# A change to a kernel

A Trainium2 kernel in raw Bass. Each change is traced through the code before it is run; then its result is given, and at the end why.

## The inputs

From the reference program:

~~~python
D_MODEL = 1024
BATCH = 1
SEQ = 128
DEPTH = 2
DEC_BATCH = 1
DEC_SEQ = 512
PAST_LEN = 128
GRID_W = 64
N_BRANCH = 4
BRANCH_W = 256
CONV_W = 3
GQA_HEADS = 4
GQA_KV_HEADS = 2
GQA_GROUP = GQA_HEADS // GQA_KV_HEADS
GQA_HEAD_DIM = 64
RET_HEADS = 4
RET_KEY_DIM = 64
RET_VAL_DIM = 64
RET_CHUNK = 128
DIFF_HEADS = 4
DIFF_HEAD_DIM = 32
Q_BLOCK = 128
ROPE_THETA = 10000.0
EPS = 1e-6
GQA_Q_W = GQA_HEADS * GQA_HEAD_DIM
GQA_KV_W = GQA_KV_HEADS * GQA_HEAD_DIM
RET_QK_W = RET_HEADS * RET_KEY_DIM
RET_V_W = RET_HEADS * RET_VAL_DIM
DIFF_QK_W = DIFF_HEADS * 2 * DIFF_HEAD_DIM
DIFF_V_W = DIFF_HEADS * 2 * DIFF_HEAD_DIM
IN_WIDTHS = (
    BRANCH_W, BRANCH_W, BRANCH_W, BRANCH_W,
    GQA_Q_W, GQA_KV_W, GQA_KV_W, BRANCH_W,
    RET_QK_W, RET_QK_W, RET_V_W, BRANCH_W,
    DIFF_QK_W, DIFF_QK_W, DIFF_V_W, BRANCH_W,
)
IN_W = sum(IN_WIDTHS)
kernel_name = "hybrid_prefix_diffusion_step"
~~~

The reference program's inputs, by name, type and shape:

~~~text
x_prompt: float32 [1, 128, 1024]
x_sample: float32 [1, 512, 1024]
cache_gqa_k: float32 [1, 2, 128, 2, 64]
cache_gqa_v: float32 [1, 2, 128, 2, 64]
cache_diff_k: float32 [1, 2, 128, 4, 2, 32]
cache_diff_v: float32 [1, 2, 128, 4, 64]
state_ret: float32 [1, 2, 2, 4, 64, 64]
c: float32 [1, 1024]
c_ctx: float32 [1024]
w_ada: float32 [2, 1024, 3072]
b_ada: float32 [2, 3072]
norm_gain: float32 [2, 1024]
w_in: float32 [2, 1024, 3840]
conv_w: float32 [2, 3, 256]
gqa_q_gain: float32 [2, 64]
gqa_k_gain: float32 [2, 64]
ret_decay: float32 [2, 2, 4]
diff_lambda: float32 [2, 4, 32]
diff_norm_gain: float32 [2, 64]
w_branch: float32 [2, 4, 256, 1024]
w_mgate: float32 [2, 1024, 4096]
w_out: float32 [2, 1024, 1024]
final_gain: float32 [1024]
~~~

## The kernel

This version passes the check below. Parts that the changes do not touch are left out, as marked.

~~~python
import math
from contextlib import ExitStack
import concourse.bass as bass
import concourse.mybir as mybir
from concourse.alu_op_type import AluOpType as ALU
ACT = mybir.ActivationFunctionType
AX = mybir.AxisListType
F32 = mybir.dt.float32
F32R = mybir.dt.float32r
P = 128
DM = 1024
KT = DM // P
DEPTH = 2
NT = 5
TOK = NT * P
HALF = TOK // 2
GRID_W = 64
RAW = 2
EARLY = 6
EARLY_SLOTS = [2, 3, 4, 5, 1]
CW = 256
WARM_ADA, WARM_TURN = 1, 2
WK = KT + 2
EPS = 1e-6
KEYS = 5 * P
CTX_KEYS = 5
O_SCALE = 2.0 ** -30
LAMBDA_INIT = [0.8 - 0.6 * math.exp(-0.3 * l) for l in range(DEPTH)]
A_BG, A_CG, A_IN, A_GATE = 0, 256, 512, 768
B_Q, B_KV, B_GATE = 1024, 1280, 1536
C_Q, C_K, C_V, C_GATE = 1792, 2048, 2304, 2560
D_Q, D_K, D_V, D_GATE = 2816, 3072, 3328, 3584
R_GAIN, R_BADA, R_CONV, R_CTX, R_C, R_END = 0, 16, 64, 76, 84, 92
C_ID, C_ONE, C_RF, C_GF, C_RB, C_GB, C_POS, C_HALF, C_END = 0, 128, 256, 384, 512, 640, 768, 772, 780
ROPE_B, ROPE_D = 4 * 2 * 64, 4 * 2 * 32
class Step:
    def __init__(self, kind, l=0, br="", t=0, h=0, n=0, kt=0, what="", part=0, comps=(), src="", col=0, branch=None,
                 c=0, blk=0, half=0, j=0, pi=0, dest="", b=0, k=0, q=0, of=None):
        self.of = of
        self.kind, self.l, self.br, self.t, self.h, self.n, self.kt = kind, l, br, t, h, n, kt
        self.what, self.part, self.comps, self.src, self.col, self.branch = what, part, comps, src, col, branch
        self.c, self.blk, self.half, self.j, self.pi, self.dest, self.b, self.k, self.q = c, blk, half, j, pi, dest, b, k, q
def spread(main, side):
    out, at = [], 0
    for i, m in enumerate(main):
        out += m
        upto = (i + 1) * len(side) // len(main)
        for s in side[at:upto]:
            out += s
        at = upto
    return out
def staged(rows):
    n = max(g for g, _, _ in rows) + 1
    out = [[] for _ in range(n)]
    for g, _, steps in sorted(rows, key=lambda r: (r[0], r[1])):
        out[g] += steps
    return out
def key_groups(l, br):
    rows = []
    for i, kt in enumerate([0, CTX_KEYS, 1, 2, 3, 4]):
        rows.append((i, 5, [Step("cat", l=l, br=br, what="k", kt=kt)]))
        rows.append((i + 1, 0, [Step("turn", l=l, br=br, what="k", kt=kt)]))
    return staged(rows)
def query_groups(l, br):
    rows = []
# ... lines 66 to 91 left out
                rows.append((e + 2, 3, [Step("oturn", l=l, br=br, t=t)]))
                rows.append((e + 3, 11, [Step("onorm", l=l, br=br, t=t, part=0)]))
                rows.append((e + 5, 11, [Step("onorm", l=l, br=br, t=t, part=1)]))
                rows.append((e + 7, 3, [Step("yturn", l=l, br=br, t=t)]))
    return staged(rows)
def retention_groups(l):
    rows = []
    for t in range(NT):
        rows.append((2 * t, 5, [Step("kdecay", l=l, t=t)]))
        rows.append((2 * t + 2, 0, [Step("delta", l=l, t=t)]))
    for i in range(3):
        rows.append((2 * NT + 2 + i, 9 * (i > 0), [Step("scan", l=l, part=i)]))
    g = 2 * NT
    for t in range(NT):
        rows.append((g, 6, [Step("qdecay", l=l, t=t)]))
        rows.append((g + 2, 3, [Step("rturn", l=l, t=t)]))
        rows.append((g + 4, 2, [Step("rscore", l=l, t=t)]))
        rows.append((g + 6, 1, [Step("rout", l=l, t=t)]))
        rows.append((g + 9, 0, [Step("oturn", l=l, br="C", t=t)]))
        rows.append((g + 9, 7, [Step("onorm", l=l, br="C", t=t, part=0)]))
        rows.append((g + 10, 8, [Step("onorm", l=l, br="C", t=t, part=1)]))
        rows.append((g + 12, 4, [Step("yturn", l=l, br="C", t=t)]))
        g += 4
    return staged(rows)
def make_plan():
    plan = []
    n_chunk = [0]
    def chunk(l, src, col, branch=None):
        c = Step("load", l=l, n=n_chunk[0], src=src, col=col, branch=branch)
        n_chunk[0] += 1
        return c
    def pieces(c):
        return [Step("split", l=c.l, n=c.n, part=i, of=c) for i in range(4 if c.branch is None else 5)]
# ... lines 125 to 128 left out
        def ysplits(br):
            return [Step("ysplit", l=l, br=br, half=h) for h in range(2)]
        def tok(src, col, dest):
            c = chunk(l, src, col)
            return c, [[Step("ztok", l=l, n=c.n, t=t, dest=dest)] for t in range(NT)]
# ... lines 134 to 148 left out
        def feat(col, dest):
            c = chunk(l, "w_in", col)
            return c, [[Step("zfeat", l=l, n=c.n, blk=b, half=h, dest=dest)] for b in range(2) for h in range(2)]
        def gates(i, pi, q):
            c = chunk(l, "w_mgate", i * DM + q * CW, branch=i)
            return c, [[Step("gate", l=l, n=c.n, blk=b, half=h),
                        Step("branch", l=l, n=c.n, blk=b, half=h, j=2 * q + b, pi=pi)]
                       for b in range(2) for h in range(2)]
# ... lines 157 to 168 left out
        def units(ch):
            out = []
            for c, us in ch:
                for k, u in enumerate(us):
                    out += [[("chunk", c, 2, 1)] * (k == 0) + [Step("pass", l=l, n=c.n, q=0, of=u[0])], [Step("pass", l=l, n=c.n, q=1, of=u[0])], u]
            return out
        def pair(two):
            (ck, _), (cq, _) = two
            k, q = units(two[:1]), units(two[1:])
            k[0][0], q[0] = ("chunk", ck, 1, 1), q[0][1:]
            q[9] = [("chunk", cq, 1, 1)] + q[9]
            kt, qt = ([sum(x[3 * t:3 * t + 3], []) for t in range(NT)] for x in (k, q))
            out = [kt[0]]
            for t in range(NT - 1):
                out += [kt[t + 1], qt[t]]
            return out + [qt[NT - 1]]
# ... lines 185 to 187 left out
            def quarter(j):
                return [Step("adat", l=0, c=4 + j, part=j % 2), *[Step("warm", part=WARM_TURN)] * (j == 2), Step("scales", l=0, part=j), Step("hquarter", l=0, part=j)]
# ... lines 190 to 317 left out
            due = [(at, s) for at, s in due if at > passes]
    assert not later and not due
    return number(out)
def number(plan):
    n = dict.fromkeys(("big", "big_act", "out", "bk", "tg", "tp", "hturn", "to", "sc", "maps", "exps", "rscore",
                       "adat", "adav", "adas", "pieces", "raw", "pow", "es", "head", "comb", "cat", "hstat", "ysplit", "msplit", "mod",
                       "square", "qturn", "kdecay", "qdecay", "ada", "asplit", "vec", "bkd", "kturn", "bturn"), 0)
    raw_total = [0] * EARLY
    chunk_used, first_piece = {}, {}
    pieces_of, es_turn, head_to, qslot_sc, last_big = {}, {}, {}, {}, {}
    raws, comb_of, v_tiles, z_tiles = {}, {}, {}, {}
    for s in plan:
        k = s.kind
        s.before = dict(n)
# ... lines 332 to 403 left out
        if k in ("turn", "pt", "hturn", "rturn") and not (k == "turn" and s.br == "B" and s.what == "q"):
            s.tp = n["tp"]
            s.tp_h = n["hturn"]
            s.tp_k = n["kturn"]
            n["tp"] += 1
            n["kturn"] += k == "turn" and s.what == "k"
        if k == "hturn":
            s.of = s
            n["hturn"] += 1
        if k in ("pv", "oturn", "yturn", "delta", "rout", "adat") or (k == "turn" and s.br == "B" and s.what == "q"):
            s.to = n["to"]
            n["to"] += 1
        if k in ("map", "rscore"):
# ... lines 417 to 478 left out
            if k in ("hstat", "vec"):
                n[k] += 1
        if k == "adat":
            s.rows_need = n["bkd"] - 1 + s.part
        if k in ("ysplit", "adat"):
            n[k] += 1
        if k in ("msplit", "kdecay", "qdecay", "square"):
            n[k] += 1
    o_last, fm_last = {}, 0
    outs = {(s.l, s.t): s.big + 1 for s in plan if s.kind == "out"}
    for s in plan:
        if s.kind == "square":
            s.of.squared = s.before["square"]
# ... lines 492 to 514 left out
def build(nc, t_in, t_out, x_mid, gate_rows):
    plan = make_plan()
    ctx = ExitStack()
    with ctx:
        def sb(name, shape, dt=F32):
            return ctx.enter_context(nc.sbuf_tensor(name, shape, dt))
        def bank(name, cols=512):
            return ctx.enter_context(nc.psum_tensor(name, [P, cols], F32))
        def sem(name):
            return ctx.enter_context(nc.semaphore(name))
# ... lines 525 to 530 left out
        za = sb("za", [P, NT, 512])
# ... lines 532 to 540 left out
        gy = sb("gy", [P, 2, TOK])
        tg = sb("tg", [P, 2, HALF])
        ra = sb("ra", [P, 512])
        rb = sb("rb", [P, 512])
        o_s = sb("o_s", [P, 2, 256])
        cst = sb("cst", [P, 256])
        small = sb("small", [P, C_END - C_HALF])
        mask = sb("mask", [P, DEPTH, 4, P])
        rope_b = sb("rope_b", [P, 4, 2, 64])
        rope_d = sb("rope_d", [P, 4, 2, 32])
        cols = sb("cols", [P, R_END])
        cond_w = sb("cond_w", [P, 2 * KT + 32])
        mod = sb("mod", [P, DEPTH, 24, 2])
        gs = sb("gs", [P, KT, 2])
        qk_gain = sb("qk_gain", [P, DEPTH, 2, 64])
        d_gain = sb("d_gain", [P, DEPTH, 64])
        neg_lam = sb("neg_lam", [P, DEPTH])
        lg = sb("lg", [P, DEPTH, 2, 4])
        dq = sb("dq", [P, DEPTH, 4, 2])
        dk = sb("dk", [P, DEPTH, 4, 2])
        cd = sb("cd", [P, DEPTH, 4])
        kc = sb("kc", [P, 256])
        st = sb("st", [P, 8])
        rs = sb("rs", [P, 8])
        ssum = sb("ssum", [P, NT])
# ... lines 566 to 568 left out
        e_sum = sb("e_sum", [P, 8])
        e_inv = sb("e_inv", [P, 2, 4, 2])
        ratio = sb("ratio", [P, 4])
        ident, ones = cst[:, 0:P], cst[:, P:2 * P]
        E, PT, CAT = 0, 4 * TOK, 6 * TOK
        catb = work[:, CAT:CAT + 1024]
        x_res = [za[:, 0:2, :].rearrange("p a b -> p (a b)"), za[:, 2:4, :].rearrange("p a b -> p (a b)"),
                 zv[:, 0:4, :].rearrange("p a b -> p (a b)"), work[:, E:E + 1024],
                 work[:, E + 1024:E + 2048]]
        gate_bc = work[:, PT:PT + 2048].rearrange("p (c n) -> p c n", c=2)
        final_gain = merged[:, 0:2, :].rearrange("p a b -> p (a b)")[:, 0:DM]
        mflat = merged[:, :, :].rearrange("p a b -> p (a b)")
        x_scaled = lambda l, t: mflat[:, (t % 2) * DM:(t % 2 + 1) * DM] if l else x_res[t]
        def raw_slot(i):
            return w_raw[:, i, 0:KT, :] if i < RAW else early_raw[:, i - RAW, :, :] if i < 5 else mflat[:, 0:KT * CW].rearrange("p (k n) -> p k n", k=KT)
        def ada_half(s):
            return raw_slot(s.slot).rearrange("p (a b) n -> p a (b n)", b=2)
        def raw_rows(s):
            a, b = s.rows
            return raw_slot(s.of.slot)[:, a:b, :] if b <= KT else w_raw[:, s.of.slot, a:b, :]
# ... lines 589 to 596 left out
        rel, pos = shape_c[:, 0:4 * P].rearrange("p (a n) -> p a n", a=4), shape_c[:, 4 * P:4 * P + 4]
        decay = work[:, PT + 5 * P:PT + 9 * P]
        neg_half = small[:, 0:8]
        rt = work[:, E:E + 1024].rearrange("p (k n) -> p k n", k=8)
# ... lines 601 to 604 left out
        G = [bank("G0"), bank("G1")]
        BK = bank("BK")
        S = bank("S", 1024)
        TP = bank("TP", 1024)
        TO = bank("TO")
        raw_in = [sem(f"raw_in{i}") for i in range(EARLY)]
        small_in = sem("small_in")
# ... lines 612 to 619 left out
        big_done, big_evac, out_evac = sem("big_done"), sem("big_evac"), sem("out_evac")
        bk_done, bk_evac, tg_used = sem("bk_done"), sem("bk_evac"), sem("tg_used")
        tp_done, tp_evac, h_half = sem("tp_done"), sem("tp_evac"), sem("h_half")
        to_done, to_evac = sem("to_done"), sem("to_evac")
# ... lines 624 to 628 left out
        hh_done, hl_done = sem("hh_done"), sem("hl_done")
        hq_act, hq_dve, hq_hi = sem("hq_act"), sem("hq_dve"), sem("hq_hi")
        y_ready, yh_done, yl_done = sem("y_ready"), sem("yh_done"), sem("yl_done")
        mh_done, ml_done = sem("mh_done"), sem("ml_done")
        onorm_done = sem("onorm_done")
        kdec_done, qdec_done, scan_done = sem("kdec_done"), sem("qdec_done"), sem("scan_done")
        gate_out, gate_in = sem("gate_out"), sem("gate_in")
        x_added, x_new, stored, cache_out = sem("x_added"), sem("x_new"), [sem(f"stored{t}") for t in range(NT)], sem("cache_out")
        y_stored = sem("y_stored")
        first_in = [sem(f"first_in{i}") for i in range(4)]
        dve_step, act_step = sem("dve_step"), sem("act_step")
        setup_act, setup_dve, setup_pe, mod_done = sem("setup_act"), sem("setup_dve"), sem("setup_pe"), sem("mod_done")
        vec_done = sem("vec_done")
# ... lines 642 to 655 left out
        def raw_chunk(s):
            return t_in[s.src][s.l][:, s.col:s.col + CW].rearrange("(k p) c -> p k c", p=P)
        block = ctx.enter_context(nc.Block())
        @block.sync
        def _(sp):
            sp.dma_start(table[R_CTX:R_C, :], t_in["c_ctx"].rearrange("(r c) -> r c", c=P)).then_inc(tables_in, 16)
            sp.dma_start(table[R_C:R_END, :], t_in["c"].rearrange("b (r c) -> (b r) c", c=P)).then_inc(tables_in, 16)
            sp.dma_start(cst[:, :], t_in["consts"][:, 0:256]).then_inc(tables_in, 16)
            sp.dma_start(table[R_GAIN:R_BADA, :], t_in["norm_gain"].rearrange("l (r c) -> (l r) c", c=P)).then_inc(tables_in, 16)
            sp.dma_start(table[R_BADA:R_CONV, :], t_in["b_ada"].rearrange("l (r c) -> (l r) c", c=P)).then_inc(tables_in, 16)
            sp.dma_start(table[R_CONV:R_CTX, :], t_in["conv_w"].rearrange("l k (r c) -> (l k r) c", c=P)).then_inc(tables_in, 16)
            sp.dma_start(small[:, :], t_in["consts"][:, C_HALF:C_END]).then_inc(small_in, 16)
            for s in plan:
                if s.kind in ("load", "asplit"):
                    if s.last and s.last.kind == "load":
                        sp.wait_ge(lo_done, s.last.last_piece)
                    elif s.last and s.last.q == 1:
                        sp.wait_ge(ada_used, s.last.a + 1)
                    elif s.last:
                        sp.wait_ge(ada_added, s.last.last_use)
                    if s.kind == "asplit":
                        sp.dma_start(ada_half(s), t_in["w_ada"][s.l][4 * P * s.half:4 * P * (s.half + 1), 512 * s.c:512 * s.c + 512]
                                     .rearrange("(k p) c -> p k c", p=P)).then_inc(raw_in[s.slot], 16)
                        continue
                    if s.kind == "load" and s.n == 0:
                        for i in range(4):
                            sp.dma_start(raw_slot(s.slot)[:, 2 * i:2 * i + 2, :], raw_chunk(s)[:, 2 * i:2 * i + 2, :]).then_inc(first_in[i], 16)
                        continue
                    sp.dma_start(raw_slot(s.slot), raw_chunk(s)).then_inc(raw_in[s.slot], 16)
                    if s.kind == "load" and s.branch is not None:
                        q = (s.col % DM)
                        sp.dma_start(w_raw[:, s.slot, KT:WK, :],
                                     t_in["w_branch"][s.l, s.branch][:, q:q + CW].rearrange("(k p) c -> p k c", p=P)
                                     ).then_inc(raw_in[s.slot], 16)
                if s.kind == "xfirst":
                    sp.dma_start(x_res[s.t], x_tile(0, s.t)).then_inc(x_in[s.t], 16)
                    if s.t == NT - 1:
                        sp.dma_start(shape_c, t_in["consts"][:, C_RF:C_HALF]).then_inc(consts_in, 16)
                        sp.dma_start(lg[:, :, :, :].rearrange("p l a h -> p (l a h)"),
                                      t_in["ret_decay"].rearrange("l a h -> (l a h)").partition_broadcast(P)).then_inc(params_in, 16)
                        sp.dma_start(rb[:, 0:256], t_in["diff_lambda"].rearrange("l a d -> (l a d)").partition_broadcast(P)).then_inc(params_in, 16)
                        sp.dma_start(qk_gain[:, :, 0, :], t_in["gqa_q_gain"].partition_broadcast(P)).then_inc(params_in, 16)
                        sp.dma_start(qk_gain[:, :, 1, :], t_in["gqa_k_gain"].partition_broadcast(P)).then_inc(params_in, 16)
                        sp.dma_start(d_gain[:, :, :], t_in["diff_norm_gain"].partition_broadcast(P)).then_inc(params_in, 16)
                        sp.dma_start(rope_b[:, :, :, :], t_in["rope_b"].rearrange("p (t a n) -> p t a n", t=4, a=2)).then_inc(consts_in, 16)
                        sp.dma_start(rope_d[:, :, :, :], t_in["rope_d"].rearrange("p (t a n) -> p t a n", t=4, a=2)).then_inc(consts_in, 16)
                if s.kind == "ynorm":
                    sp.wait_ge(x_new, 2 * s.t + s.part + 1)
                    half = slice(512 * s.part, 512 * s.part + 512)
                    sp.dma_start(y_tile(s.t)[:, half], x_res[s.t][:, half]).then_inc(y_stored, 16)
            sp.wait_ge(y_stored, 32 * NT)
        @block.gpsimd
        def _(pool):
            for t in range(2):
                pool.dma_start(x_res[t], x_tile(0, t)).then_inc(x_in[t], 16)
            pool.wait_ge(small_in, 16)
            for s in plan:
                if s.kind == "hstat":
                    if s.t == (0 if s.l else 2):
                        if s.l > 0:
                            pool.wait_ge(to_done, s.before["to"])
                        pool.dma_start(kc[:, :], t_in["cache_diff_k"][0, s.l].rearrange("t h c d -> t (h c d)")).then_inc(cache_in, 16)
                        pool.dma_start(zv[:, NT, :], t_in["cache_diff_v"][0, s.l].rearrange("t h d -> t (h d)")).then_inc(cache_in, 16)
# ... lines 719 to 784 left out
        def kv_view(br, what, src):
            if what == "q":
                c = catb[:, 0:512].rearrange("p (m a b d) -> p m a b d", m=4, a=2, b=2)
                x = src.rearrange("p (m d) -> p m d", m=4).unsqueeze(2).broadcast_to([P, 4, 2, 32])
                return x, c[:, :, 0, :, :], c[:, :, 1, :, :]
            m, d = (8, 32) if br == "D" else (2, 64)
            c = catb[:, 0:2 * m * d].rearrange("p (m w d) -> p m w d", m=m, w=2)
            return src[:, 0:m * d].rearrange("p (m d) -> p m d", m=m), c[:, :, 0, :], c[:, :, 1, :]
        def cat_source(s):
            if s.what == "k":
                return kc[:, :] if s.kt == 0 else za[:, 0 if s.kt == CTX_KEYS else s.kt, 256:512]
            return za[:, s.t, 128 * s.part:128 * s.part + 128]
        def key_slots(s, upper):
            a, b = (64, 128) if upper else (0, 64)
            blocks = 4 if s.br == "D" else 2
            src = TP[a:b, 0:blocks * P].rearrange("p (m n) -> p m n", m=blocks)
            keys = slice(s.kt * P, (s.kt + 1) * P)
            own, other = (int(upper), int(upper)) if s.br == "D" else (0, 1)
            return src, k_stack[a:b, own:2 * blocks:2, keys], k_stack[64 - a:128 - a, other:2 * blocks:2, keys]
        def cat_tile(s):
            return s.t if s.what == "q" else 0 if s.kt == CTX_KEYS else s.kt
        def e_slot(i):
            return work[:, E + i * TOK:E + (i + 1) * TOK]
        def p_slot(m):
            at = (PT, PT + TOK, E + 2 * TOK, E + 3 * TOK)[m.p_slot] + m.p_at
            return work[:, at:at + (P if m.t == 0 else TOK)]
        def y_source(br):
            return merged[:, 2:4, :] if br == "A" else gy[:, :, :]
        A_SLOT = {"bg": 0, "cg": 2, "in": 4, "agate": 6}
        @block.scalar
        def _(act):
            steps = [0]
            def after(ins):
                steps[0] += 1
                ins.then_inc(act_step, 1)
                act.wait_ge(act_step, steps[0])
            act.wait_ge(cols_ready, 1)
            nc.scalar.activation(tanh_c, cols[:, R_CTX:R_END], ACT.Tanh, scale=0.5).then_inc(tanh_done, 1)
            for s in plan:
                k = s.kind
                if k == "decays" and s.part == 0:
                    act.wait_ge(setup_dve, 1)
                    after(nc.scalar.activation(o_s[:, 0, 0:16], o_s[:, 0, 0:16], ACT.Exp, scale=-1.0))
                    nc.scalar.activation(o_s[:, 0, 16:32], o_s[:, 0, 0:16], ACT.Ln, bias=1.0).then_inc(setup_act, 1)
                    nc.scalar.activation(e_sum[:, 0:4], msq[:, 0:4], ACT.Exp).then_inc(setup_act, 1)
                elif k == "mask":
                    i = 4 * s.l + s.h
                    act.wait_ge(setup_dve, 2)
                    if s.h == 0:
                        for d in range(2):
                            nc.scalar.activation(dq[:, s.l, :, d], lg[:, s.l, d, :], ACT.Exp, scale=pos[:, d:d + 1])
                            nc.scalar.activation(dk[:, s.l, :, d], lg[:, s.l, d, :], ACT.Exp, scale=pos[:, 2 + d:3 + d])
                            nc.scalar.activation(cd[64 * d:64 * d + 64, s.l, :], lg[64 * d:64 * d + 64, s.l, d, :], ACT.Exp, scale=float(P))
                    if i >= 2:
                        act.wait_ge(mask_done, i - 1)
                    for d in range(2):
                        nc.scalar.activation(decay[:, P * (2 * (i % 2) + d):P * (2 * (i % 2) + d + 1)],
                                             rel[:, 2 * d, :], ACT.Exp, scale=lg[:, s.l, d, s.h:s.h + 1]).then_inc(mask_exp, 1)
                if k == "split":
                    if s.n:
# ... lines 845 to 851 left out
                    a, b = s.rows
                    nc.scalar.activation(w_hi[:, s.n % 2, a:b, :], raw_rows(s), ACT.Copy).then_inc(hi_done, 1)
                elif k == "hstat":
                    if s.l == 0:
# ... lines 856 to 902 left out
                if k in ("ztok", "zfeat", "gate"):
# ... lines 904 to 920 left out
                    if k == "ztok":
                        t = s.t
                        dests = s.what if s.pi else [s.dest]
                        for i, dest in enumerate(dests):
# ... lines 925 to 932 left out
                            ins = nc.scalar.activation(dst, z, ACT.Copy, scale=scale)
                        ins.then_inc(big_evac, 1)
                    elif k == "zfeat":
                        half = slice(s.half * HALF, (s.half + 1) * HALF)
                        dst = gy[:, s.blk, half] if s.dest == "gate" else merged[:, A_SLOT[s.dest] + s.blk, half]
                        if s.dest in ("gate", "agate"):
                            nc.scalar.activation(dst, g[:, 0:HALF], ACT.Copy, scale=0.25)
                            nc.scalar.activation(tg[:, s.tg % 2, :], g[:, 0:HALF], ACT.Tanh, scale=0.5).then_inc(big_evac, 1)
                        else:
                            nc.scalar.activation(dst, g[:, 0:HALF], ACT.Copy).then_inc(big_evac, 1)
                    else:
                        nc.scalar.activation(tg[:, s.tg % 2, :], g[:, 0:HALF], ACT.Tanh, scale=0.5).then_inc(big_evac, 1)
                elif k == "cat":
                    if s.what == "k" and s.kt == 0:
                        act.wait_ge(cache_in, 64 * s.l + (32 if s.br == "D" else 64))
                    elif (s.br, cat_tile(s)) == ("D", 0):
                        act.wait_ge(big_evac, s.before["big_act"])
                    else:
                        act.wait_ge(vec_done, vec_index[(s.l, s.br, cat_tile(s))])
                    act.wait_ge(tp_done, s.cat_free)
                    if s.br == "B":
                        act.wait_ge(to_done, s.cat_free_to)
                    x, hi, lo = kv_view(s.br, s.what, cat_source(s))
                    nc.scalar.activation(hi.bitcast(F32R), x, ACT.Copy).then_inc(cat_hi, 1)
                elif k == "turn" and s.br == "B" and s.what == "q":
                    act.wait_ge(to_done, s.to + 1)
                    act.wait_ge(sc_done, s.q_free)
                    raw = TO[:, 0:2 * P].rearrange("p (m n) -> p m n", m=2)
                    nc.scalar.activation(q_stack[0:64, s.qs % 2, 0:4:2, :], raw[0:64], ACT.Copy)
                    nc.scalar.activation(q_stack[64:128, s.qs % 2, 1:4:2, :], raw[64:128], ACT.Copy).then_inc(q_high, 1)
                elif k == "turn":
                    act.wait_ge(tp_done, s.tp + 1)
                    if s.what == "k":
                        act.wait_ge(sc_done, s.before["sc"])
                        src, own, other = key_slots(s, False)
                        nc.scalar.activation(own, src, ACT.Copy)
                        nc.scalar.activation(other, src, ACT.Copy).then_inc(tp_evac, 1)
                    else:
                        act.wait_ge(sc_done, s.q_free)
                        nc.scalar.activation(q_stack[:, s.qs % 2, :, :], TP[:, 0:512].rearrange("p (m n) -> p m n", m=4),
                                             ACT.Copy).then_inc(tp_evac, 1)
                elif k == "map":
                    if s.l > 0 and (s.br, s.t, s.h) == ("D", 0, 0):
                        for t in (3, 4):
                            act.wait_ge(stored[t], 16 * s.l)
                        act.wait_ge(to_done, s.before["to"])
                    act.wait_ge(max_ready, s.map + 1)
                    for i, c in enumerate(s.comps):
                        if s.e_free[i]:
                            act.wait_ge(tp_done, s.e_free[i])
                        col = (s.es + i) % 8
                        if s.t == 0:
# ... lines 985 to 990 left out
                elif k == "pt":
                    n = P if s.t == 0 else TOK
                    act.wait_ge(tp_done, s.tp + 1)
                    if s.pt_free:
                        act.wait_ge(to_done, s.pt_free)
                    nc.scalar.activation(p_slot(s), TP[:, 0:n], ACT.Copy).then_inc(tp_evac, 1)
                elif k == "rturn":
                    act.wait_ge(to_done, s.before["to"])
                    act.wait_ge(tp_done, s.tp + 1)
                    nc.scalar.activation(rt, TP[:, :].rearrange("p (k n) -> p k n", k=8), ACT.Copy).then_inc(tp_evac, 1)
                elif k == "ysplit":
                    if s.br == "A":
                        act.wait_ge(y_ready, 4 * s.l + 2 * s.half + 2)
                    else:
                        act.wait_ge(to_evac, s.before["to"])
                    act.wait_ge(bk_done, s.before["bk"])
                    half = slice(s.half * HALF, (s.half + 1) * HALF)
                    nc.scalar.activation(y_hi[:, :, half], y_source(s.br)[:, :, half], ACT.Copy).then_inc(yh_done, 1)
                elif k == "msplit":
                    act.wait_ge(tg_used, s.before["tg"])
                    act.wait_ge(big_done, s.before["big"])
                    t = slice(s.t * P, (s.t + 1) * P)
                    nc.scalar.activation(h_hi[:, :, t], merged[:, :, t], ACT.Copy).then_inc(mh_done, 1)
        @block.vector
        def _(dve):
            steps = [0]
            def after(*ins):
                for i in ins:
                    i.then_inc(dve_step, 1)
                steps[0] += len(ins)
                dve.wait_ge(dve_step, steps[0])
            V = nc.vector
            def ask_rstd(s, src, m, width, scratch, eps=EPS):
                after(V.tensor_tensor(scratch, src, src, ALU.mult))
                dve.wait_ge(pow_done, s.pow - 1)
                after(V.tensor_reduce(msq[:, 0:m], scratch, AX.X, ALU.add))
                V.tensor_scalar(st[:, 0:m], msq[:, 0:m], 1.0 / width, eps, ALU.mult, ALU.add).then_inc(pow_ask, 1)
# ... lines 1028 to 1039 left out
            for s in plan:
# ... lines 1041 to 1053 left out
                    dve.wait_ge(setup_act, 2)
                    for l in range(DEPTH):
                        after(V.tensor_scalar(neg_lam[:, l:l + 1], e_sum[:, 2 * l + 1:2 * l + 2], LAMBDA_INIT[l], None, ALU.subtract))
                        after(V.tensor_tensor(neg_lam[:, l:l + 1], neg_lam[:, l:l + 1], e_sum[:, 2 * l:2 * l + 1], ALU.subtract))
                    V.tensor_tensor(lgf, lgf, o_s[:, 0, 16:32], ALU.subtract).then_inc(setup_dve, 1)
                    dve.wait_ge(setup_dve, 2)
                elif k == "mask":
                    i = 4 * s.l + s.h
                    dve.wait_ge(mask_exp, 2 * (i + 1))
                    f, b = (decay[:, P * (2 * (i % 2) + d):P * (2 * (i % 2) + d + 1)] for d in range(2))
                    after(V.tensor_tensor(f, f, rel[:, 1, :], ALU.mult), V.tensor_tensor(b, b, rel[:, 3, :], ALU.mult))
                    V.tensor_tensor(mask[:, s.l, s.h, :], f, b, ALU.add).then_inc(mask_done, 1)
                if k == "lowpart":
# ... lines 1067 to 1070 left out
                if k == "ada":
                    if s.half == 0:
                        continue
                    dve.wait_ge(ada_used, s.a + 1)
                    dve.wait_ge(to_done, s.before["to"])
                    for part in range(2):
                        V.tensor_copy(ada_rows[:, part * CW:(part + 1) * CW], BK[:, part * CW:(part + 1) * CW]).then_inc(bk_evac, 1)
                elif k == "adat":
                    dve.wait_ge(to_done, s.to + 1)
                    b0 = R_BADA + 24 * s.l + 2 * s.c
                    m = mod[:, s.l, 2 * s.c:2 * s.c + 2, :]
# ... lines 1082 to 1324 left out
                elif k == "delta":
                    dve.wait_ge(tp_done, s.before["tp"])
                    dve.wait_ge(to_done, s.to + 1)
                    src = TO[:, 0:256].rearrange("p (h n) -> p h n", h=4)
                    if s.t == 0:
# ... lines 1330 to 1342 left out
                        after(V.tensor_tensor(tmp, states[a:a + 64, at, :, :], cd[a:a + 64, s.l, :].unsqueeze(2).broadcast_to([64, 4, 64]), ALU.mult))
                        ins = V.tensor_tensor(states[a:a + 64, to, :, :], states[a:a + 64, to, :, :], tmp, ALU.add)
                        if i < 2:
                            after(ins)
                        else:
                            ins.then_inc(scan_done, 1)
                elif k == "qdecay":
                    dve.wait_ge(tp_done, s.before["tp"])
                    x = za[:, s.t, 0:256].rearrange("p (h d) -> p h d", h=4).unsqueeze(2).broadcast_to([P, 4, 2, 64])
                    V.tensor_tensor(catb[:, 0:512].rearrange("p (h a d) -> p h a d", h=4, a=2), x,
                                    dq[:, s.l, :, :].unsqueeze(3).broadcast_to([P, 4, 2, 64]), ALU.mult).then_inc(qdec_done, 1)
                elif k == "rscore":
                    dve.wait_ge(to_done, s.before["to"])
                    dve.wait_ge(sc_done, s.sc + 1)
                    V.tensor_tensor(smask.rearrange("p (i a) n -> p a i n", a=2),
                                    S[:, :].rearrange("p (a i n) -> p a i n", a=2, i=4)[:, :, 0:2, :],
                                    mask[:, s.l, :, :].rearrange("p (i a) n -> p a i n", a=2), ALU.mult).then_inc(sm_done, 1)
                elif k == "rout":
                    dve.wait_ge(to_done, s.to + 1)
                    V.tensor_copy(o_fm, TO[:, 0:256]).then_inc(to_evac, 1)
                elif k == "msplit":
# ... lines 1364 to 1378 left out
                elif k == "ystat":
                    dve.wait_ge(pow_done, s.pow - 1)
                    dve.wait_ge(sq_done, NT + s.before["square"])
                    after(V.tensor_reduce(ssum[:, s.t:s.t + 1], qsum[:, s.t, :], AX.X, ALU.add))
                    V.tensor_scalar(st[:, s.t:s.t + 1], ssum[:, s.t:s.t + 1], 1.0 / DM, EPS, ALU.mult, ALU.add).then_inc(pow_ask, 1)
# ... lines 1384 to 1390 left out
        def _(pe):
            mm = nc.tensor.matmul
            def tp_free(s):
                if s.tp:
                    pe.wait_ge(tp_evac, s.tp)
                if s.tp_h:
                    pe.wait_ge(h_half, s.tp_h)
                if s.tp_k:
                    pe.wait_ge(k_upper, s.tp_k)
            pe.wait_ge(tables_in, 16 * 6)
            nc.tensor.transpose(TP[:, 0:R_END], table[0:R_END, :], ident[0:R_END, 0:R_END]).then_inc(setup_pe, 1)
            pe.wait_ge(cond_ready, 1)
            for s in plan:
                k = s.kind
                if k in ("pass", "ztok", "zfeat", "gate", "out"):
                    i = s.q if k == "pass" else 2
# ... lines 1407 to 1409 left out
                    if i == 0 and s.bank_free:
                        pe.wait_ge(big_evac if s.bank_free[0] == "act" else out_evac, s.bank_free[1])
                    if s.kind == "ztok" and s.dest in ("dk", "dq"):
                        pe.wait_ge(hl_done if i else hh_done, NT * s.l + s.t + 1)
                    elif s.kind == "out":
                        pe.wait_ge(ml_done if i else mh_done, NT * s.l + s.t + 1)
                    else:
                        pe.wait_ge(hl_done, NT * (s.l + 1))
                    pe.wait_ge(hi_done, s.pieces if s.piece0 is None or i else s.piece0 + 1)
                    w = s.n % 2
                    token = s.kind in ("ztok", "out")
# ... lines 1421 to 1543 left out
                elif k == "pv":
# ... lines 1545 to 1551 left out
                    for b in s.comps:
                        for i, vt in enumerate(tiles):
                            for c in range(2):
                                v = 64 * (2 * b + c) if s.br == "D" else 64 * b
                                ins = mm(TO[64 * c:64 * c + 64, P * b:P * b + P], zv[:, vt, v:v + 64],
                                         p_slot(s.turns[2 * b + c])[:, i * P:(i + 1) * P],
                                         start=i == 0, stop=i == len(tiles) - 1, tile_position=(0, 64 * c))
                    ins.then_inc(to_done, 1)
                elif k == "oturn":
                    pe.wait_ge(to_evac, s.to)
                    for b in range(2):
                        ins = nc.tensor.transpose(TO[:, b * P:(b + 1) * P], o_fm[:, b * P:(b + 1) * P], ident)
                    ins.then_inc(to_done, 1)
                elif k == "yturn":
                    pe.wait_ge(to_evac, s.to)
                    pe.wait_ge(onorm_done, on_index[(s.l, s.br, s.t)])
                    for b in range(2):
                        ins = nc.tensor.transpose(TO[:, b * P:(b + 1) * P], o_s[:, s.t % 2, b * P:(b + 1) * P], ident)
                    ins.then_inc(to_done, 1)
                elif k == "delta":
                    pe.wait_ge(to_evac, s.to)
                    pe.wait_ge(kdec_done, NT * s.l + s.t + 1)
                    for h in range(4):
                        ins = mm(TO[:, 64 * h:64 * h + 64], kdec[:, h, :, :].rearrange("p a n -> p (a n)"), zv[:, s.t, 64 * h:64 * h + 64],
                                 start=True, stop=True)
                    ins.then_inc(to_done, 1)
                elif k == "rturn":
                    tp_free(s)
                    pe.wait_ge(qdec_done, NT * s.l + s.t + 1)
                    for i in range(8):
                        src = catb[:, i * P:(i + 1) * P] if i < 4 else za[:, s.t, (i - 4) * P:(i - 3) * P]
                        ins = nc.tensor.transpose(TP[:, i * P:(i + 1) * P], src, ident)
                    ins.then_inc(tp_done, 1)
                elif k == "rscore":
                    if s.sc_exp:
                        pe.wait_ge(exp_done, s.sc_exp)
                    if s.sc_sm:
                        pe.wait_ge(sm_done, s.sc_sm)
                    if s.before["adas"]:
                        pe.wait_ge(as_evac, s.before["adas"])
                    pe.wait_ge(tp_evac, s.before["tp"])
                    for h in range(4):
                        r = slice(64 * (h % 2), 64 * (h % 2) + 64)
                        at = 512 * (h % 2) + P * (h // 2)
                        ins = mm(S[:, at:at + P], rt[r, 6 + h // 2, :], rt[r, 4 + h // 2, :], start=True, stop=True)
                    ins.then_inc(sc_done, 1)
                elif k == "rout":
                    pe.wait_ge(to_evac, s.to)
                    pe.wait_ge(sm_done, s.before["rscore"])
                    if s.t:
                        pe.wait_ge(scan_done, 2 * (s.l + 1))
                    for b in range(2):
                        for c in range(2):
                            h = 2 * b + c
                            ins = mm(TO[64 * c:64 * c + 64, P * b:P * b + P], zv[:, s.t, 64 * h:64 * h + 64], smask[:, h, :],
                                     start=True, stop=s.t == 0, tile_position=(0, 64 * c))
                        for c in range(2 if s.t else 0):
                            h = 2 * b + c
                            ins = mm(TO[64 * c:64 * c + 64, P * b:P * b + P], states[:, s.t - 1, h, :], rt[:, h, :],
                                     start=False, stop=True, tile_position=(0, 64 * c))
                    ins.then_inc(to_done, 1)
INS = ["x_prompt", "x_sample", "cache_gqa_k", "cache_gqa_v", "cache_diff_k", "cache_diff_v", "state_ret", "c", "c_ctx",
       "w_ada", "b_ada", "norm_gain", "w_in", "conv_w", "gqa_q_gain", "gqa_k_gain", "ret_decay", "diff_lambda",
       "diff_norm_gain", "w_branch", "w_mgate", "w_out", "final_gain"]
OUTS = [("y_prompt", (1, P, DM)), ("y_sample", (1, 4 * P, DM)), ("gqa_k", (1, DEPTH, P, 2, 64)), ("gqa_v", (1, DEPTH, P, 2, 64)),
        ("diff_k", (1, DEPTH, P, 4, 2, 32)), ("diff_v", (1, DEPTH, P, 4, 64)), ("state", (1, DEPTH, 2, 4, 64, 64))]
def shape_constants(np):
# ... lines 1619 to 1622 left out
    rel = (np.arange(P)[None, :] - np.arange(P)[:, None]).astype(f)
    c[:, C_RF:C_RF + P], c[:, C_GF:C_GF + P] = np.maximum(rel, 0), rel >= 0
    c[:, C_RB:C_RB + P], c[:, C_GB:C_GB + P] = np.maximum(-rel, 0), rel <= 0
    p = np.arange(P)
    c[:, C_POS:C_POS + 4] = np.stack([p + 1, P - p, P - 1 - p, p], 1)
    c[:, C_HALF:C_HALF + 8] = -0.5
    tabs = []
    for dim in (64, 32):
        t = np.arange(4 * P)
        inv = (10000.0 ** (-np.arange(dim // 4, dtype=f) / f(dim // 4))).astype(f)
        ang = np.concatenate([(t // GRID_W)[:, None].astype(f) * inv, (t % GRID_W)[:, None].astype(f) * inv], -1)
        cos, sin = np.cos(ang), np.sin(ang)
        tab = np.stack([np.concatenate([cos, cos], -1), np.concatenate([-sin, sin], -1)], 1).astype(f)
        tabs.append(np.ascontiguousarray(tab.reshape(4, P, 2, dim).transpose(1, 0, 2, 3).reshape(P, -1)))
    return c, tabs[0], tabs[1]
def kernel(**inputs):
# ... lines 1639 to 1644 left out
    t_in = {n: nc.dram_tensor("in_" + n, a.shape, F32, kind="ExternalInput").ap() for n, a in arrays.items()}
    t_out = {n: nc.dram_tensor("out_" + n, shape, F32, kind="ExternalOutput").ap() for n, shape in OUTS}
    x_mid = nc.dram_tensor("x_mid", (NT * P, DM), F32, kind="Internal").ap()
    gate_rows = nc.dram_tensor("gate_rows", (DEPTH, 2, DM), F32, kind="Internal").ap()
# ... lines 1649 to 1652 left out
~~~

## The check

Each version is built for the chip and then run in the instruction-level simulator with its race detector on. The run must end, and the outputs must be finite and agree with the reference within bounds. A version can fail by a data race, a semaphore race, a deadlock, NaN or inf, wrong values, a read of memory that it has not written, or a refusal by the build. The simulator fills memory that was never written with NaN and refuses most reads of bytes that still belong to an earlier tile.

## Change 1, to the kernel above

~~~diff
--- before.py
+++ after.py
@@ -31,7 +31,7 @@
 C_Q, C_K, C_V, C_GATE = 1792, 2048, 2304, 2560
 D_Q, D_K, D_V, D_GATE = 2816, 3072, 3328, 3584
 R_GAIN, R_BADA, R_CONV, R_CTX, R_C, R_END = 0, 16, 64, 76, 84, 92
-C_ID, C_ONE, C_RF, C_GF, C_RB, C_GB, C_POS, C_HALF, C_END = 0, 128, 256, 384, 512, 640, 768, 772, 780
+C_ID, C_ONE, C_RF, C_GF, C_RB, C_GB, C_POS, C_HALF, C_QPOS, C_END = 0, 128, 256, 384, 512, 640, 768, 772, 780, 1036
 ROPE_B, ROPE_D = 4 * 2 * 64, 4 * 2 * 32
 class Step:
     def __init__(self, kind, l=0, br="", t=0, h=0, n=0, kt=0, what="", part=0, comps=(), src="", col=0, branch=None,
@@ -95,7 +95,7 @@
                 rows.append((e + 7, 3, [Step("yturn", l=l, br=br, t=t)]))
     return staged(rows)
 def retention_groups(l):
-    rows = []
+    rows = [(2 * NT, 0, [Step("qtable", l=l)])]
     for t in range(NT):
         rows.append((2 * t, 5, [Step("kdecay", l=l, t=t)]))
         rows.append((2 * t + 2, 0, [Step("delta", l=l, t=t)]))
@@ -103,7 +103,6 @@
         rows.append((2 * NT + 2 + i, 9 * (i > 0), [Step("scan", l=l, part=i)]))
     g = 2 * NT
     for t in range(NT):
-        rows.append((g, 6, [Step("qdecay", l=l, t=t)]))
         rows.append((g + 2, 3, [Step("rturn", l=l, t=t)]))
         rows.append((g + 4, 2, [Step("rscore", l=l, t=t)]))
         rows.append((g + 6, 1, [Step("rout", l=l, t=t)]))
@@ -321,7 +320,7 @@
 def number(plan):
     n = dict.fromkeys(("big", "big_act", "out", "bk", "tg", "tp", "hturn", "to", "sc", "maps", "exps", "rscore",
                        "adat", "adav", "adas", "pieces", "raw", "pow", "es", "head", "comb", "cat", "hstat", "ysplit", "msplit", "mod",
-                       "square", "qturn", "kdecay", "qdecay", "ada", "asplit", "vec", "bkd", "kturn", "bturn"), 0)
+                       "square", "qturn", "kdecay", "ada", "asplit", "vec", "bkd", "kturn", "bturn", "rdec"), 0)
     raw_total = [0] * EARLY
     chunk_used, first_piece = {}, {}
     pieces_of, es_turn, head_to, qslot_sc, last_big = {}, {}, {}, {}, {}
@@ -407,6 +406,8 @@
             s.tp_k = n["kturn"]
             n["tp"] += 1
             n["kturn"] += k == "turn" and s.what == "k"
+            s.tp_r = n["rdec"]
+            n["rdec"] += k == "rturn" and s.t > 0
         if k == "hturn":
             s.of = s
             n["hturn"] += 1
@@ -482,7 +483,7 @@
             s.rows_need = n["bkd"] - 1 + s.part
         if k in ("ysplit", "adat"):
             n[k] += 1
-        if k in ("msplit", "kdecay", "qdecay", "square"):
+        if k in ("msplit", "kdecay", "square"):
             n[k] += 1
     o_last, fm_last = {}, 0
     outs = {(s.l, s.t): s.big + 1 for s in plan if s.kind == "out"}
@@ -544,7 +545,9 @@
         rb = sb("rb", [P, 512])
         o_s = sb("o_s", [P, 2, 256])
         cst = sb("cst", [P, 256])
-        small = sb("small", [P, C_END - C_HALF])
+        small = sb("small", [P, C_QPOS - C_HALF])
+        qpos = sb("qpos", [P, 2, P])
+        lg_rows = sb("lg_rows", [P, DEPTH, 2, 2])
         mask = sb("mask", [P, DEPTH, 4, P])
         rope_b = sb("rope_b", [P, 4, 2, 64])
         rope_d = sb("rope_d", [P, 4, 2, 32])
@@ -556,7 +559,6 @@
         d_gain = sb("d_gain", [P, DEPTH, 64])
         neg_lam = sb("neg_lam", [P, DEPTH])
         lg = sb("lg", [P, DEPTH, 2, 4])
-        dq = sb("dq", [P, DEPTH, 4, 2])
         dk = sb("dk", [P, DEPTH, 4, 2])
         cd = sb("cd", [P, DEPTH, 4])
         kc = sb("kc", [P, 256])
@@ -572,6 +574,7 @@
         ident, ones = cst[:, 0:P], cst[:, P:2 * P]
         E, PT, CAT = 0, 4 * TOK, 6 * TOK
         catb = work[:, CAT:CAT + 1024]
+        q_table = catb[:, 0:512].rearrange("p (a m n) -> p a m n", a=2, m=2)
         x_res = [za[:, 0:2, :].rearrange("p a b -> p (a b)"), za[:, 2:4, :].rearrange("p a b -> p (a b)"),
                  zv[:, 0:4, :].rearrange("p a b -> p (a b)"), work[:, E:E + 1024],
                  work[:, E + 1024:E + 2048]]
@@ -632,6 +635,7 @@
         mh_done, ml_done = sem("mh_done"), sem("ml_done")
         onorm_done = sem("onorm_done")
         kdec_done, qdec_done, scan_done = sem("kdec_done"), sem("qdec_done"), sem("scan_done")
+        qpos_in, rows_ready, qtable_done = sem("qpos_in"), sem("rows_ready"), sem("qtable_done")
         gate_out, gate_in = sem("gate_out"), sem("gate_in")
         x_added, x_new, stored, cache_out = sem("x_added"), sem("x_new"), [sem(f"stored{t}") for t in range(NT)], sem("cache_out")
         y_stored = sem("y_stored")
@@ -664,7 +668,7 @@
             sp.dma_start(table[R_GAIN:R_BADA, :], t_in["norm_gain"].rearrange("l (r c) -> (l r) c", c=P)).then_inc(tables_in, 16)
             sp.dma_start(table[R_BADA:R_CONV, :], t_in["b_ada"].rearrange("l (r c) -> (l r) c", c=P)).then_inc(tables_in, 16)
             sp.dma_start(table[R_CONV:R_CTX, :], t_in["conv_w"].rearrange("l k (r c) -> (l k r) c", c=P)).then_inc(tables_in, 16)
-            sp.dma_start(small[:, :], t_in["consts"][:, C_HALF:C_END]).then_inc(small_in, 16)
+            sp.dma_start(small[:, :], t_in["consts"][:, C_HALF:C_QPOS]).then_inc(small_in, 16)
             for s in plan:
                 if s.kind in ("load", "asplit"):
                     if s.last and s.last.kind == "load":
@@ -691,6 +695,7 @@
                     sp.dma_start(x_res[s.t], x_tile(0, s.t)).then_inc(x_in[s.t], 16)
                     if s.t == NT - 1:
                         sp.dma_start(shape_c, t_in["consts"][:, C_RF:C_HALF]).then_inc(consts_in, 16)
+                        sp.dma_start(qpos[:, :, :], t_in["consts"][:, C_QPOS:C_END].rearrange("p (a n) -> p a n", a=2)).then_inc(qpos_in, 16)
                         sp.dma_start(lg[:, :, :, :].rearrange("p l a h -> p (l a h)"),
                                       t_in["ret_decay"].rearrange("l a h -> (l a h)").partition_broadcast(P)).then_inc(params_in, 16)
                         sp.dma_start(rb[:, 0:256], t_in["diff_lambda"].rearrange("l a d -> (l a d)").partition_broadcast(P)).then_inc(params_in, 16)
@@ -832,7 +837,6 @@
                     act.wait_ge(setup_dve, 2)
                     if s.h == 0:
                         for d in range(2):
-                            nc.scalar.activation(dq[:, s.l, :, d], lg[:, s.l, d, :], ACT.Exp, scale=pos[:, d:d + 1])
                             nc.scalar.activation(dk[:, s.l, :, d], lg[:, s.l, d, :], ACT.Exp, scale=pos[:, 2 + d:3 + d])
                             nc.scalar.activation(cd[64 * d:64 * d + 64, s.l, :], lg[64 * d:64 * d + 64, s.l, d, :], ACT.Exp, scale=float(P))
                     if i >= 2:
@@ -950,6 +954,8 @@
                     else:
                         act.wait_ge(vec_done, vec_index[(s.l, s.br, cat_tile(s))])
                     act.wait_ge(tp_done, s.cat_free)
+                    if s.before["rdec"]:
+                        act.wait_ge(qdec_done, s.before["rdec"])
                     if s.br == "B":
                         act.wait_ge(to_done, s.cat_free_to)
                     x, hi, lo = kv_view(s.br, s.what, cat_source(s))
@@ -994,10 +1000,18 @@
                     if s.pt_free:
                         act.wait_ge(to_done, s.pt_free)
                     nc.scalar.activation(p_slot(s), TP[:, 0:n], ACT.Copy).then_inc(tp_evac, 1)
+                elif k == "qtable":
+                    act.wait_ge(rows_ready, 1)
+                    act.wait_ge(qpos_in, 16)
+                    act.wait_ge(tp_done, s.before["tp"])
+                    for a in range(2):
+                        for m in range(2):
+                            ins = nc.scalar.activation(q_table[:, a, m, :], qpos[:, a, :], ACT.Exp, scale=lg_rows[:, s.l, a, m:m + 1])
+                    ins.then_inc(qtable_done, 1)
                 elif k == "rturn":
                     act.wait_ge(to_done, s.before["to"])
                     act.wait_ge(tp_done, s.tp + 1)
-                    nc.scalar.activation(rt, TP[:, :].rearrange("p (k n) -> p k n", k=8), ACT.Copy).then_inc(tp_evac, 1)
+                    nc.scalar.activation(rt[:, 4:8, :], TP[:, 0:512].rearrange("p (k n) -> p k n", k=4), ACT.Copy).then_inc(tp_evac, 1)
                 elif k == "ysplit":
                     if s.br == "A":
                         act.wait_ge(y_ready, 4 * s.l + 2 * s.half + 2)
@@ -1057,6 +1071,8 @@
                         after(V.tensor_tensor(neg_lam[:, l:l + 1], neg_lam[:, l:l + 1], e_sum[:, 2 * l:2 * l + 1], ALU.subtract))
                     V.tensor_tensor(lgf, lgf, o_s[:, 0, 16:32], ALU.subtract).then_inc(setup_dve, 1)
                     dve.wait_ge(setup_dve, 2)
+                    after(V.tensor_copy(lg_rows[0:64, :, :, :], lg[0:64, :, :, 0:4:2]))
+                    V.tensor_copy(lg_rows[64:128, :, :, :], lg[64:128, :, :, 1:4:2]).then_inc(rows_ready, 1)
                 elif k == "mask":
                     i = 4 * s.l + s.h
                     dve.wait_ge(mask_exp, 2 * (i + 1))
@@ -1346,11 +1362,16 @@
                             after(ins)
                         else:
                             ins.then_inc(scan_done, 1)
-                elif k == "qdecay":
-                    dve.wait_ge(tp_done, s.before["tp"])
-                    x = za[:, s.t, 0:256].rearrange("p (h d) -> p h d", h=4).unsqueeze(2).broadcast_to([P, 4, 2, 64])
-                    V.tensor_tensor(catb[:, 0:512].rearrange("p (h a d) -> p h a d", h=4, a=2), x,
-                                    dq[:, s.l, :, :].unsqueeze(3).broadcast_to([P, 4, 2, 64]), ALU.mult).then_inc(qdec_done, 1)
+                elif k == "rturn" and s.t:
+                    dve.wait_ge(tp_done, s.tp + 1)
+                    dve.wait_ge(to_done, s.before["to"])
+                    dve.wait_ge(qtable_done, s.l + 1)
+                    for a in range(2):
+                        for odd in range(2):
+                            r = slice(64 * odd, 64 * odd + 64)
+                            ins = V.tensor_tensor(rt[64 * a:64 * a + 64, odd:4:2, :], TP[r, 0:256].rearrange("p (m n) -> p m n", m=2),
+                                                  q_table[r, a, :, :], ALU.mult)
+                    ins.then_inc(qdec_done, 1)
                 elif k == "rscore":
                     dve.wait_ge(to_done, s.before["to"])
                     dve.wait_ge(sc_done, s.sc + 1)
@@ -1397,6 +1418,8 @@
                     pe.wait_ge(h_half, s.tp_h)
                 if s.tp_k:
                     pe.wait_ge(k_upper, s.tp_k)
+                if s.tp_r:
+                    pe.wait_ge(qdec_done, s.tp_r)
             pe.wait_ge(tables_in, 16 * 6)
             nc.tensor.transpose(TP[:, 0:R_END], table[0:R_END, :], ident[0:R_END, 0:R_END]).then_inc(setup_pe, 1)
             pe.wait_ge(cond_ready, 1)
@@ -1577,10 +1600,9 @@
                     ins.then_inc(to_done, 1)
                 elif k == "rturn":
                     tp_free(s)
-                    pe.wait_ge(qdec_done, NT * s.l + s.t + 1)
-                    for i in range(8):
-                        src = catb[:, i * P:(i + 1) * P] if i < 4 else za[:, s.t, (i - 4) * P:(i - 3) * P]
-                        ins = nc.tensor.transpose(TP[:, i * P:(i + 1) * P], src, ident)
+                    pe.wait_ge(big_evac, s.before["big_act"])
+                    for i in range(4):
+                        ins = nc.tensor.transpose(TP[:, i * P:(i + 1) * P], za[:, s.t, i * P:(i + 1) * P], ident)
                     ins.then_inc(tp_done, 1)
                 elif k == "rscore":
                     if s.sc_exp:
@@ -1600,6 +1622,7 @@
                     pe.wait_ge(sm_done, s.before["rscore"])
                     if s.t:
                         pe.wait_ge(scan_done, 2 * (s.l + 1))
+                        pe.wait_ge(qdec_done, s.before["rdec"])
                     for b in range(2):
                         for c in range(2):
                             h = 2 * b + c
@@ -1626,6 +1649,7 @@
     p = np.arange(P)
     c[:, C_POS:C_POS + 4] = np.stack([p + 1, P - p, P - 1 - p, p], 1)
     c[:, C_HALF:C_HALF + 8] = -0.5
+    c[:, C_QPOS:C_QPOS + 2 * P] = np.concatenate([p + 1, P - p])[None, :]
     tabs = []
     for dim in (64, 32):
         t = np.arange(4 * P)
~~~

### Trace

1. The diff, hunk by hunk.
- Constants: `C_QPOS` = 780, `C_END` = 1036.
- `retention_groups`: a "qtable" step at group 10, priority 0; "qdecay" is dropped.
- `number`: counter "rdec" replaces "qdecay"; `s.tp_r` is recorded on TP steps.
- SBUF: `small` keeps 8 columns; `qpos` [128,2,128] and `lg_rows` [128,2,2,2] are new; `dq` is gone.
- `q_table` aliases `catb[:, 0:512]`.
- Semaphores `qpos_in`, `rows_ready`, `qtable_done` are new.
- SP: a DMA fills `qpos`.
- ACT: the `dq` Exp is dropped; "cat" waits `qdec_done`; "qtable" writes `q_table`; "rturn" copies `TP[:, 0:512]` into `rt[:, 4:8, :]`.
- DVE: two copies fill `lg_rows`; "rturn" with t > 0 reads `TP[r, 0:256]` and `q_table`, writes `rt` slots 0 to 3, increments `qdec_done`.
- PE: `tp_free` waits `qdec_done`; "rturn" does four transposes after `big_evac`; "rout" waits `qdec_done`.
- Host: columns 780 to 1035 hold p+1 and 128-p.

2. Space and constants. `qpos` adds 1024 bytes per partition, `lg_rows` 32, and `dq` frees 64. The total cannot be formed, since several `sb` lines are left out. The allocation of `c` in `shape_constants` is left out too. The DMA reads 780:1036, which is 256 columns, matching 2 × 128.

3. `lg_rows`. The writer of `lg` is `V.tensor_tensor(lgf, lgf, ...).then_inc(setup_dve, 1)`, followed by `dve.wait_ge(setup_dve, 2)`, so the copies read finished values. `0:4:2` gives heads 0, 2 and `1:4:2` heads 1, 3. The first copy is wrapped in `after`, the second carries `rows_ready`; both halves are complete when ACT passes `act.wait_ge(rows_ready, 1)`. `qpos_in` has one DMA and one wait for 16.

4. Values. After the transposes, TP block m (columns 128m onward, m = 0, 1) holds q of heads 2m (partitions 0 to 63) and 2m+1 (64 to 127), tokens along the columns. `q_table[p, a, m, n]` = exp(qpos[a, n] × lg of head 2m + (p ≥ 64)). The old `dq` used `pos` columns p+1 and P-p per token, the same exponents. Old `rt[:, h, :]` had direction a on partitions 64a. New: `rt[64a:64a+64, odd:4:2, :]` gives slots odd and odd+2, i.e. head 2m+odd. For a=1, odd=0, m=1: slot 2, head 2, backward decay. Layout agrees. `rt` slots 4 to 7 again hold the four `za` blocks that "rscore" reads.

5. Operand legality. The DVE product has one PSUM input and one SBUF input, both starting at partition 64·odd; the output starts at 64a. The Trainium skill, "PSUM — Partial Sum Buffer", allows at most one tensor input from PSUM, and that is met. The quadrant hang needs two SBUF inputs, which this instruction lacks. The four outputs are disjoint. Shapes are [64,2,128] throughout. The ACT scale is a [128,1] fp32 pointer.

6. `qdec_done` counts. Four increments per layer (t = 1 to 4). Layer 0: "rturn" t=0 has tp_r 0, t=1 has 0, t=2 has 1, t=4 has 3. "rout" t=1 at group 20 follows "rturn" t=1 (group 16), and also "rturn" t=2 (group 20, priority 3) only after it, since "rout" has priority 1; `before["rdec"]` = 1. "rout" t=4 needs 4; layer 1 ends at 8. All values are reached. DVE "rturn" t=2 waits `to_done` ≥ `before["to"]`, which includes "rout" t=1, so `rt` slots 0 to 3 are not overwritten under it. No cycle: "rout" t=1 needs only DVE "rturn" t=1, earlier in plan order.

7. `catb` reuse. "qtable" waits `tp_done` ≥ `before["tp"]`, as the removed "qdecay" did. Branch B query turns count on `to_done`; whether one reads `catb` ahead of "qtable" depends on the left-out lines and plan order. Later "cat" steps wait `qdec_done` ≥ `before["rdec"]`, covering DVE readers that come earlier in the plan. `qtable_done` is 1, then 2, matching `s.l + 1`.

8. Removed waits. The old PE "rturn" waited `qdec_done`; the new one waits `big_evac` ≥ `before["big_act"]`, covering ACT's writes of `za`. Next TP writers wait both `tp_evac` and `qdec_done` ≥ `s.tp_r`, so PE does not overwrite TP under the DVE read.

9. TP bank. `TP = bank("TP", 1024)` is 4096 bytes per partition, two banks; columns 0 to 511 are the first 2 KiB bank. For t=1, PE ends with `ins.then_inc(tp_done, 1)`. ACT waits `to_done` ≥ `before["to"]` and `tp_done` ≥ `s.tp + 1`, then reads `TP[:, 0:512]` on all four quadrants. DVE waits the same two values plus `qtable_done`, long satisfied, then reads `TP[0:64, 0:256]` and `TP[64:128, 0:256]`. Does anything order the two readers? DVE has no wait on `tp_evac` in this step; ACT has no wait on `qdec_done` in "rturn". The preceding DVE steps wait only on counters of earlier plan steps, which cannot include this ACT copy. Both engines are released by the same increment. The Trainium skill, "PSUM — Partial Sum Buffer", states that two engines on the same bank and quadrant at once raise a collision, ScalarE read against VectorE read included, whatever the columns. The old code had ACT alone reading TP here. The existing key turn splits by quadrant instead: ACT takes `key_slots(s, False)`, partitions 0 to 63, and `k_upper` counts the other half. The new step has no such split. The accesses are unordered in the same bank and quadrants, for t = 1 to 4 of both layers.

10. SBUF overlap in that step. ACT writes `rt` slots 4 to 7, DVE slots 0 to 3, disjoint bytes; `rt` lies at `work[:, 0:1024]`, apart from `catb` at 3840 onward.

11. Weighing. Values, counts and operands hold on the printed lines. The unordered ScalarE and VectorE reads of the first TP bank exist on every schedule, first at "rturn" t=1 of layer 0. A `catb` conflict in step 7 is only possible and would be of the same class. The forecast is a PSUM bank conflict, a data race, with some chance that the detector leaves read against read unreported.

Verdict before the run: it fails with a data race (chance of passing: 22 in 100).

### Result

The version failed with a data race.

~~~text
PsumBankConflict: PSUM bank conflict (core 0): DVE READ(TP) and the earlier Activation READ(TP) both use PSUM bank 5, partitions 0-31, and nothing orders them: the earlier instruction is Activation instruction #476 and engine DVE is only synchronized with Activation instructions through #475.
Prior Instruction I-1784 : ACT Activation wait:S[tp_done]>=69 out=[dt.float32@work_set+512:[[4864, 128], [1, 512]]] in=[dt.float32@TP_set:[[1024, 128], [1, 512]], 0, 1, 0] func=ActivationFunctionType.Copy  update:S[tp_evac]++1
Current Instruction I-5260 : DVE TensorTensor wait:S[qtable_done]>=1 out=[dt.float32@work_set:[[4864, 64], [256, 2], [1, 128]]] in=[dt.float32@TP_set:[[1024, 64], [1, 256]], dt.float32@work_set+3840:[[4864, 64], [1, 256]]] op=AluOpType.mult 
~~~

## Trying a fix

Step 9 found this fault. Activation #476, waiting `tp_done` for 69, is its `TP[:, 0:512]` copy; I-5260 is its DVE product, ordered only through #475. One repair is to order the readers: DVE can wait for that copy's `tp_evac`; the copy needs all four quadrants.

~~~diff
--- before.py
+++ after.py
@@ -1364,5 +1364,5 @@
                             ins.then_inc(scan_done, 1)
                 elif k == "rturn" and s.t:
-                    dve.wait_ge(tp_done, s.tp + 1)
+                    dve.wait_ge(tp_evac, s.tp + 1)
                     dve.wait_ge(to_done, s.before["to"])
                     dve.wait_ge(qtable_done, s.l + 1)
~~~

ACT increments `tp_evac` when its copy completes, and that copy waited for the transposes, so the new wait covers both. `tp_free` and "rscore" use the same numbering, making `s.tp + 1` the likely exact count. ACT needs nothing from this DVE step, so no cycle arises, and the next TP writer still waits on `qdec_done`. No space is added. A hidden conflict over `catb` or `work` in layer 1 remains possible; passing is more likely. Chance of passing: 77 in 100.

The patched version passed the check.

The pass confirms that with `tp_evac` the DVE products come after the ACT copy; the patched version was not run on a chip. The patch cures the fault: the wait replaced the weaker `tp_done` wait, and the copy must end before DVE reads the same bank and quadrants. The forecast's "ACT needs nothing from this DVE step" holds only for the copy of the same step: later "cat" steps on ACT wait for `qdec_done`. Those waits come after that copy in ACT's program, so they close no cycle. The numbering of `tp_evac` partly rests on left-out lines, as "likely" in the forecast admits.

## Why change 1 failed

The deciding rule comes from the Trainium skill, "PSUM — Partial Sum Buffer": two engines on one bank and quadrant at once collide, reads against reads included. In the earlier kernel the ACT copy was the only reader of TP in this step, which protected it. On a chip the page reports status 1004 and mostly wrong data for readers that collide; this version was not run on a chip.

The trace in hindsight. Step 9 decided it, by the real cause. Step 11 placed it first in layer 0, at t = 1, and the result agrees with layer 0. The result settles the doubt of step 11: the checker does report read against read. Step 2 left the space total and the allocation of `c` open; the build was accepted and the run started. Step 7 rested on the left-out plan order for the possible `catb` conflict; the patched version keeps "qtable" and its waits unchanged and passed, so the simulator found no such race. Step 9's remark that `k_upper` counts the other half of the key turn rested on left-out DVE lines.

To carry over. When a change lets a second engine read or write a PSUM bank that another engine uses, check that one access is ordered after the other's completion, directly or through other waits, or that the two use different banks or quadrants. Two readers that both wait on the producer's semaphore are not ordered against each other by it.
